# A change to a kernel

A Trainium2 kernel in raw Bass. Each change is traced through the code before it is run; then its result is given, and at the end why.

## The inputs

From the reference program:

~~~python
D_MODEL = 1024
BATCH = 1
SEQ = 256
DEPTH = 1
DEC_BATCH = 8
DEC_SEQ = 4
PAST_LEN = 1024
PAGE_SIZE = 128
NSA_HEADS = 8
NSA_KV_HEADS = 2
NSA_GROUP = NSA_HEADS // NSA_KV_HEADS
NSA_DH = 64
CMP_BLOCK = 32
CMP_STRIDE = 16
CMP_HIDDEN = 128
SLC_BLOCK = 64
SLC_TOPK = 16
WINDOW = 512
Q_BLOCK = 128
HG_HEADS = 4
HG_DK = 128
HG_DV = 128
HG_CHUNK = 64
N_EXPERTS = 32
TOP_K = 4
D_EXPERT = D_MODEL
SWIGLU_LIMIT = 7.0
SWIGLU_ALPHA = 1.702
EPS = 1e-6
NEG_INF = -1e30
FORCE_SCORE = 1e4
Q_W = NSA_HEADS * NSA_DH
KV_W = NSA_KV_HEADS * NSA_DH
NSA_GATE_W = 3 * NSA_HEADS
HG_QK_W = HG_HEADS * HG_DK
HG_V_W = HG_HEADS * HG_DV
SPLIT_SIZES = (Q_W, KV_W, KV_W, KV_W, KV_W, KV_W, KV_W, NSA_GATE_W, HG_QK_W, HG_QK_W, HG_V_W, HG_V_W, D_MODEL, D_MODEL)
IN_W = sum(SPLIT_SIZES)
kernel_name = 'nsa_hgrn2_gated_moe_decode_step'
~~~

The reference program's inputs, by name, type and shape:

~~~text
x_prompt: float32 [1, 256, 1024]
x_sample: float32 [8, 4, 1024]
c_prompt: float32 [1, 1024]
c_sample: float32 [8, 1024]
cache_cmp: float32 [1, 80, 128, 2, 2, 64]
cache_sel: float32 [1, 80, 128, 2, 2, 64]
state_win: float32 [1, 8, 512, 2, 2, 64]
state_hgrn: float32 [1, 8, 4, 128, 128]
page_table: int32 [8, 8]
w_ada: float32 [1, 1024, 6144]
b_ada: float32 [1, 6144]
norm_mix_pre: float32 [1, 1024]
norm_mix_post: float32 [1, 1024]
norm_ffn_pre: float32 [1, 1024]
norm_ffn_post: float32 [1, 1024]
w_in: float32 [1, 1024, 5400]
cmp_pe: float32 [1, 2, 32, 64]
cmp_w1: float32 [1, 2, 2048, 128]
cmp_w2: float32 [1, 2, 128, 64]
hg_lb_logits: float32 [2, 512]
hg_norm: float32 [1, 128]
w_branch_a: float32 [1, 512, 1024]
w_branch_b: float32 [1, 512, 1024]
w_out: float32 [1, 1024, 1024]
w_router: float32 [1, 1024, 32]
b_router: float32 [1, 32]
w_up: float32 [1, 32, 1024, 2048]
b_up: float32 [1, 32, 2048]
w_down: float32 [1, 32, 1024, 1024]
b_down: float32 [1, 32, 1024]
~~~

## The kernel

This version passes the check below. Parts that the changes do not touch are left out, as marked.

~~~python
from contextlib import ExitStack
import numpy as np
import concourse.bass as bass
from concourse import mybir
F32 = mybir.dt.float32
I32 = mybir.dt.int32
U32 = mybir.dt.uint32
ALU = mybir.AluOpType
ACT = mybir.ActivationFunctionType
AX = mybir.AxisListType.X
P = 128
D = 1024
KD = D // P
TP, NB, TS = 256, 8, 4
NS = NB * TS
PAST, PAGE = 1024, 128
NPG = PAST // PAGE
G, R, DH, H = 2, 4, 64, 8
WIN = 512
NCMP = PAST // 16 - 1
NCMP_P = TP // 16 - 1
# ... lines 22 to 26 left out
for _n, _w in (("q", 512), ("kc", 128), ("vc", 128), ("ks", 128), ("vs", 128), ("kw", 128), ("vw", 128), ("gn", 24),
               ("hq", 512), ("hf", 512), ("hi", 512), ("hg", 512), ("ga", 1024), ("gb", 1024)):
    OFF[_n] = IN_W
    IN_W += _w
ZW = OFF["ga"]
NZ = -(-ZW // 512)
# ... lines 33 to 38 left out
SEL_W = PAST + NS
# ... lines 40 to 45 left out
def _put(name, a):
    t = np.zeros((P, a.shape[1]), np.float32)
    t[:a.shape[0]] = a
    CONSTS[name] = (sum(x.shape[1] for x in _cat), a.shape[1])
    _cat.append(t)
def const_table():
    _cat.clear()
    p = np.arange(P)
    _put("ident", np.eye(P))
    _put("pages", (p[:, None] == (p // 16)[None, :]) * 1.0)
    _put("p16", (p % 16)[:, None])
    _put("tri", (p[:, None] <= p[None, :]) * 1.0)
    _put("stri", (p[:, None] < p[None, :]) * 1.0)
    dist = P + p[:, None] - np.arange(2 * P)[None, :]
    _put("nd", np.where(dist >= 0, -dist, FAR))
    for i in range(2):
        dist = i * P + p[:, None] - (16 * np.arange(16)[None, :] + 31)
        _put(f"ndc{i}", np.where(dist >= 0, -dist, FAR))
    _put("rowv", np.stack([(p >= 31) * 1.0, np.ones(P)], 1))
# ... lines 65 to 70 stand in the diff
    _put("slot1", np.broadcast_to(np.arange(1, SLOT + 1), (P, SLOT)))
    _put("chunk0", np.broadcast_to(SLOT * np.arange(NCHUNK) - 1, (P, NCHUNK)))
    rb, rr, rt = p // 16, (p // 4) % 4, p % 4
    _put("rdiag", (rr[:, None] == np.arange(4)[None, :]) * 1.0)
    _put("expand", (np.arange(NS)[:, None] == (rb * TS + rt)[None, :]) * 1.0)
    _put("gsum", ((rb[:, None] == rb[None, :]) & (rt[:, None] == rt[None, :])) * 1.0)
    _put("slope", np.stack([2.0 ** -(g * R + rr + 1.0) for g in range(G)], 1))
    qpos = PAST + rt
    nb, nt = np.arange(NS) // TS, np.arange(NS) % TS
    new = np.where((nb[None, :] == rb[:, None]) & (nt[None, :] <= rt[:, None]),
                   -(rt[:, None] - nt[None, :]).astype(np.float64), FAR)
    at = np.arange(PAST)
    _put("ndsel", np.concatenate([-(qpos[:, None] - (8 * (at % P) + at // P)[None, :]), new], 1))
    at = np.arange(WIN)
    d = qpos[:, None] - (PAST - WIN + 4 * (at % P) + at // P)[None, :]
    _put("ndwin", np.concatenate([np.where(d < WIN, -d, FAR), new], 1))
    _put("ndcs", -(qpos[:, None] - (16 * np.arange(64)[None, :] + 31)))
    return np.concatenate(_cat, 1).astype(np.float32)
# ... lines 89 to 102 stand in the diff
RING_AT = {s: n for n, s in enumerate(RING)}
def slab_at(i):
    return i % 3
# ... lines 106 to 108 left out
UNITS = [(i, branch, g) for i in range(2) for branch in range(3) for g in range(G)]
# ... lines 110 to 114 left out
        before = [s for s in after_ if s in todo]
# ... lines 116 to 157 left out
        for half in range(2):
# ... lines 159 to 166 left out
        for n, (s, (engine, us, before)) in enumerate(todo.items()):
# ... lines 168 to 173 left out
        engine, us, _ = todo.pop(s)
# ... lines 175 to 180 left out
def build(nc, A, O):
    with ExitStack() as ctx:
        arena_w = 53200
        arena = ctx.enter_context(nc.sbuf_tensor("arena", [P, arena_w], F32))
        banks = [ctx.enter_context(nc.psum_tensor(f"bank{i}", [P, 512], F32)) for i in range(8)]
        sems = {}
        def S(name):
            name = STEP_OF[name][0] if name in STEP_OF else name
            if name not in sems:
                sems[name] = ctx.enter_context(nc.semaphore(name))
            return sems[name]
        def after(eng, name):
            eng.wait_ge(S(name), STEP_OF[name][1])
        place = {"at": 0}
        def take(n, *shape):
            a = place["at"]
            place["at"] = a + n
            assert place["at"] <= arena_w, place["at"]
            return view(a, n, *shape)
        def view(a, n, *shape):
            v = arena[:, a:a + n]
            if len(shape) == 2:
                v = v.rearrange("p (a b) -> p a b", b=shape[1])
            elif len(shape) == 3:
                v = v.rearrange("p (a b c) -> p a b c", b=shape[1], c=shape[2])
            elif len(shape) == 4:
                v = v.rearrange("p (a b c d) -> p a b c d", b=shape[1], c=shape[2], d=shape[3])
            return v
        ctab = take(CONST.shape[1])
        def C(name, rows=P, r0=0):
            o, w = CONSTS[name]
            return ctab[r0:r0 + rows, o:o + w]
        ident = C("ident")
        x_at = place["at"]
        x = take(3 * D, 3, D)
        mod = take(8 * P, 8, P)
        mod0 = take(4 * P, 4, P)
        gate_rows = take(2 * D, 2, D)
        mod_rows_at = place["at"]
        mod_rows = take(4 * D, 2, 2, D)
        ones = take(P)
        wr = take(KD * E, KD, E)
        br = take(E)
# ... lines 224 to 230 stand in the diff
        sm = {"at": 0}
        def tiny(n):
            a = sm["at"]
# ... lines 234 to 241 left out
        sg_gate = tiny(3 * 24).rearrange("p (a b) -> p a b", b=24)
# ... lines 243 to 248 left out
        pconst = tiny(2)
# ... lines 250 to 260 left out
        z = take(3 * ZW, 3, ZW)
        gates = take(2 * KD * (TP + NS), NGATE, TP + NS)
# ... lines 263 to 271 left out
        bada = view(misc, 8 * P, 8, P)
# ... lines 273 to 276 left out
        peT = view(misc + 10 * P + KD * 32 + 4 * P, 32)
        prow = view(misc + 10 * P + KD * 32 + 4 * P + 64, 2 * P, 2, P)
        raw_at = arena_w - 4096
# ... lines 280 to 286 stand in the diff
        sel_raw = [view(slab0 + 4096 * ((b // 2 + 1) % 3) + 2048 * (b % 2) if b < 6 else gates_at + 2048 * (b - 6), 2048, 8, 256)
                   for b in range(NB)]
        sSs_at = kept + 2048
        sSs = view(sSs_at, 2 * SEL_W, 2, SEL_W)
        pTs_at = sSs_at + 2 * SEL_W
# ... lines 292 to 297 stand in the diff
        h_rows = mod.rearrange("p a b -> p (a b)")
        dram = {}
        def internal(name, shape):
# ... lines 301 to 318 left out
        NC_ALL = NB * NCMP + NCMP_P
        gate_at = x_at + 3 * D + 12 * P
        kcT = view(gate_at, 520)
        vcb = view(gate_at + 520, 9 * P, 9, P)
        w2 = view(gate_at + 520 + 9 * P, 2 * DH, 2, DH)
        w1 = view(mod_rows_at, 4 * D, 32, P)
# ... lines 325 to 342 left out
        gl = ftake(3 * 512, 3, 512)
        lb = mod0.rearrange("p a b -> p (a b)")
# ... lines 345 to 393 left out
        bias = view(mod_rows_at, 2 * D)
# ... lines 395 to 410 left out
        def _(sp):
            sp.dma_start(ctab[:, 0:FIRST], A["const"][:, 0:FIRST]).then_inc(S("ld_const0"), 16)
            sp.dma_start(pt8[0:NPG], A["page_table"].rearrange("b n -> n b"), allow_slow_non_contiguous=True).then_inc(S("ld_pt8"), 16)
# ... lines 414 to 421 left out
            for v in range(2):
                sp.dma_start(w1[DH * v:DH * v + DH], A["cmp_w1"][0, v].rearrange("(s d) h -> d s h", d=DH)).then_inc(S("ld_w1"), 16)
# ... lines 424 to 438 left out
            for j in range(4):
                src = A["b_ada"][0].rearrange("(n j c) -> j n c", j=4, c=P)[j, 4:12]
                sp.dma_start(bada[32 * j:32 * j + 32], src.unsqueeze(0).broadcast_to([32, 8, P])).then_inc(S("ld_bada"), 16)
# ... lines 442 to 454 left out
            sp.wait_ge(S("mod_v"), 12)
            sp.dma_start(arena[:, kept:kept + 2 * 1024].rearrange("p (b c) -> p b c", b=2),
                         A["state_win"][0, 6:8].rearrange("b (p s) k g d -> p b (s k g d)", s=4)).then_inc(S("ld_win2"), 16)
            sp.wait_ge(S("zin_a"), NZ)
            sp.wait_ge(S("zin_v"), NZ)
# ... lines 460 to 472 left out
            sp.dma_start(lb, A["hg_lb_logits"][0:1].broadcast_to([P, 512])).then_inc(S("ld_hg"), 16)
# ... lines 474 to 565 left out
        def _(pe):
# ... lines 567 to 569 left out
            mm(banks[6][:, 0:NB], C("pages", NPG), pt_f[0:NPG], start=True, stop=True).then_inc(S("idx_ps"), 1)
# ... lines 571 to 573 left out
            last.then_inc(S("sct_ps"), 1)
            pe.wait_ge(S("ld_pe"), 48)
            nc.tensor.transpose(banks[4][:, 0:32], pe_rows[0:32], ident[0:32, 0:32])
            nc.tensor.transpose(banks[4][:, 64:88], brow[0:24], ident[0:24, 0:24]).then_inc(S("peT_ps"), 1)
# ... lines 578 to 599 left out
            def position_terms():
                after(pe, "peT")
                pe.wait_ge(S("hT"), 3)
                for s in range(32):
                    for v in range(2):
                        half = slice(DH * v, DH * v + DH)
                        last = mm(banks[6 + v][0:1, 0:P], peT[half, s:s + 1], w1[half, s], start=s == 0, stop=s == 31)
                last.then_inc(S("prow_ps"), 1)
# ... lines 608 to 610 left out
                last.then_inc(S("pconst_ps"), 1)
            def convolve(g):
                for s in range(32):
                    for v in range(2):
                        half = slice(DH * v, DH * v + DH)
                        src = kvT[half, g, s % 16].rearrange("p (b c) -> p b c", c=64)[:, :, s // 16:s // 16 + NCMP]
                        last = mm(banks[2 * g + v][:, 0:NB * NCMP], w1[half, s], src, start=s == 0, stop=s == 31)
# ... lines 618 to 624 stand in the diff
                for k in range(KD):
                    for j in range(4):
                        last = mm(bank[32 * j:32 * j + 32, 0:P], scT[:, k], slabs[slab_at(i)][:, k, P * j:P * j + P],
                                  start=k == 0, stop=k == KD - 1)
                last.then_inc(S("slab_used"), 1)
            for q in range(4):
                pe.wait_ge(S(f"pair_out{q}"), NB)
            pe.wait_ge(S("ld_w1"), 48)
            convolve(0)
            after(pe, "peT")
# ... lines 635 to 647 stand in the diff
                for g in range(2):
                    last = mm(banks[4 + b // 4][0:NCMP, P * (b % 4) + DH * g:P * (b % 4) + DH * g + DH],
                              geT[:, 1, g, NCMP * b:NCMP * b + NCMP], w2[:, 1], start=True, stop=True)
            last.then_inc(S("comp_ps"), 1)
            def sample_inputs():
                pe.wait_ge(S("zin_a"), 3)
                pe.wait_ge(S("zin_v"), 3)
                pe.wait_ge(S("mod_v"), 11)
# ... lines 656 to 659 left out
                last.then_inc(S("sq_ps"), 1)
                pe.wait_ge(S("mod_v"), 12)
# ... lines 662 to 664 left out
                last.then_inc(S("own_ps"), 1)
            def compressed_scores():
                after(pe, "sq")
                after(pe, "own_T")
                for g in range(G):
                    for b in range(NB):
                        mm(banks[7 * g][32 * (b // 2):32 * (b // 2) + 32, 0:NCMP], qb(g, b),
                           kcT[DH * g:DH * g + DH, NCMP * b:NCMP * b + NCMP], start=b % 2 == 0, stop=b % 2 == 1)
                for g in range(G):
                    last = mm(banks[7 * g][:, 320:320 + 2 * NS], qf[DH * g:DH * g + DH].rearrange("p b r t -> p (b r t)"),
                              knT[DH * g:DH * g + DH].rearrange("p n t -> p (n t)"), start=True, stop=True)
                after(pe, "sg_gate")
                mm(banks[0][:, 400:424], C("expand", NS), sg_gate[0:NS, 2], start=True, stop=True).then_inc(S("score_ps"), 1)
                pe.wait_ge(S("zin_a"), NZ - 1)
# ... lines 679 to 686 stand in the diff
                for g in range(2):
                    mm(banks[4][DH * g:DH * g + DH, 160:160 + NCMP_P], w2[:, 0], geTo[:, 0, g, 0:NCMP_P], start=True, stop=True)
                for g in range(2):
                    last = mm(banks[5][0:NCMP_P, 160 + DH * g:160 + DH * g + DH], geTo[:, 1, g, 0:NCMP_P], w2[:, 1],
                              start=True, stop=True)
                last.then_inc(S("own_comp"), 1)
            def importance():
                after(pe, "imp")
                pe.wait_ge(S("zin_a"), NZ)
                pe.wait_ge(S("zin_v"), NZ)
                mm(banks[2][:, 0:32], C("gsum"), imp, start=True, stop=True).then_inc(S("imp_ps"), 1)
            qb = lambda g, b: qz[DH * g:DH * g + DH, 32 * b:32 * b + 32]
            four = lambda b: slice(32 * (b // 2), 32 * (b // 2) + 32)
            def to_ring(what, n):
# ... lines 701 to 705 left out
                else:
                    pe.wait_ge(S("zin_v"), NZ - 1)
                    pe.wait_ge(S("zin_a"), NZ - 1)
                return banks[6 + at % 2]
            def window_keys(b):
                pe.wait_ge(S("ld_win" if b < 6 else "ld_win2"), 16)
                bank = to_ring("win", b)
                for s in range(4):
                    last = nc.tensor.transpose(bank[:, P * s:P * s + P], win_raw[b][:, s, 0:P], ident)
                last.then_inc(S("tr_ps"), 1)
            def window_scores(b):
                pe.wait_ge(S("tr"), RING_AT["win", b] + 1)
                if b == 0:
                    pe.wait_ge(S("zin_a"), NZ)
                    pe.wait_ge(S("zin_v"), NZ)
                for g in range(G):
                    last = mm(banks[1 + 2 * g][four(b), :], qb(g, b), kTb[b % 2][DH * g:DH * g + DH, 0:512],
                              start=b % 2 == 0, stop=b % 2 == 1)
                last.then_inc(S("score_b"), 1)
            def selected_keys(b):
                pe.wait_ge(S(f"ld_raw{b}" if b < 4 else f"ld_sel{b}"), 48 if b < 4 else 16)
                for half in range(2):
                    bank = to_ring("sel", 2 * b + half)
# ... lines 729 to 731 left out
            def selected_scores(b):
                pe.wait_ge(S("tr"), RING_AT["sel", 2 * b + 1] + 1)
                if b == 0:
                    pe.wait_ge(S("scores_in"), 1)
                    after(pe, "own_a")
                for c in range(2):
                    for g in range(G):
                        last = mm(banks[2 - g + 2 * c][four(b), :], qb(g, b), kTb[b % 2][DH * g:DH * g + DH, 512 * c:512 * c + 512],
                                  start=b % 2 == 0, stop=b % 2 == 1)
                last.then_inc(S("score_b"), 1)
            def probs_T(what, n, done):
                pe.wait_ge(S("probs"), done)
                bank = to_ring(what, n)
                src, w, tiles = {"cmp": (sSc, NCMP, 1), "win_p": (sSw, WIN_W, 5), "sel_p": (sSs, SEL_W, 9)}[what]
                for t in range(2 * n, min(2 * n + 2, tiles)):
                    c = min(P, w - P * t)
                    for g in range(G):
                        last = nc.tensor.transpose(bank[0:c, 256 * (t % 2) + P * g:256 * (t % 2) + P * g + P],
# ... lines 750 to 752 left out
            def compressed_values():
                pe.wait_ge(S("tr"), RING_AT["cmp", 0] + 1)
                after(pe, "own_v")
                for b in range(NB):
                    last = mm(out_of(b), pTs[0:NCMP, 0, b], vcb[0:NCMP, b], start=True, stop=False)
# ... lines 758 to 766 left out
                            last = mm(out_of(b), pTs[0:NS, t, b], zc(2, new, P), start=False, stop=what == "sel_p")
                if 2 * n + 1 >= tiles:
                    last.then_inc(S("pv_ps"), 1)
# ... lines 770 to 776 stand in the diff
                    if n == 11:
                        sample_inputs()
                    continue
# ... lines 780 to 786 left out
                def columns(k, c, w):
                    if n == 0:
                        return slab[:, k].rearrange("p (g r d) -> p r g d", g=G, r=R)[:, c // P:(c + w) // P]
# ... lines 790 to 797 left out
                        wj = min(P, w - P * j)
                        last = mm(b2[32 * j:32 * j + 32, 0:wj], hT[:, k, 2 * P:2 * P + NS], columns(k, P * j, wj),
                                  start=first, stop=final)
# ... lines 801 to 810 stand in the diff
            window_scores(1)
            window_keys(3)
            compressed_values()
# ... lines 814 to 831 left out
            pe.wait_ge(S("zin_a"), NZ)
            pe.wait_ge(S("zin_v"), NZ)
            for i in range(2):
                bank = to_ring("pq", 2 * i)
                for r in range(R):
                    last = nc.tensor.transpose(bank[:, P * r:P * r + P], z[:, i, P * r:P * r + P], ident)
                last.then_inc(S("tr_ps"), 1)
                bank = to_ring("pq", 2 * i + 1)
                for n, name in enumerate(("ks", "kw")):
                    last = nc.tensor.transpose(bank[:, P * n:P * n + P], zc(i, name, P), ident)
# ... lines 842 to 989 left out
            for n in range(8):
                h, half = n // 2, n % 2
# ... lines 992 to 1038 left out
            last.then_inc(S("lg_ps"), 1)
# ... lines 1040 to 1049 left out
            last.then_inc(S("cnt_ps"), 1)
            after(pe, "nch")
            mm(banks[4][:, 0:E], nchT[0:E], C("stri", E)[:, 0:E], start=True, stop=True)
            mm(banks[4][:, E:2 * E], nchT[0:E], C("tri", E)[:, 0:E], start=True, stop=True).then_inc(S("base_ps"), 1)
# ... lines 1054 to 1110 left out
        def _(act):
            fn = nc.scalar.activation
            act.wait_ge(S("ld_c"), 32)
            after(act, "zeroed")
            fn(sc32[0:1 + NB], c9[0:1 + NB], ACT.Silu).then_inc(S("silu_c"), 1)
            def root_mean_square(i, seq):
                r = ROWS[i]
                act.wait_ge(S("ss"), seq + 1)
                fn(rt_[0:r, i:i + 1], ss[0:r, i:i + 1], ACT.Sqrt, bias=eps_t[0:r], scale=1.0 / D).then_inc(S("rms"), 1)
# ... lines 1120 to 1126 left out
            for b in range(NB):
                for q in (0, 2):
                    act.wait_ge(S("pair_ps"), 4 * b + q + 1)
                    nc.scalar.copy(tokens_of(b, q, 0), groups_of(banks[q], 0))
                    nc.scalar.copy(tokens_of(b, q, 1), groups_of(banks[q], 1)).then_inc(S(f"pair_out{q}"), 1)
# ... lines 1132 to 1135 left out
            after(act, "pconst")
            for g in range(G):
                act.wait_ge(S("pre_ps"), g + 1)
                for v in range(2):
                    fn(geT[:, v, g, 0:NB * NCMP], banks[2 * g + v][:, 0:NB * NCMP], ACT.Gelu_apprx_tanh, bias=pconst[:, v:v + 1]
                       ).then_inc(S("gelu"), 1)
            after(act, "comp_ps")
            nc.scalar.copy(kcT[:, 0:NB * NCMP], banks[7][:, 0:NB * NCMP]).then_inc(S("comp_a"), 1)
            def exps(src, width, groups, seq):
                act.wait_ge(S("s_max"), seq)
                for g in groups:
                    last = fn(src[:, g, 0:width], src[:, g, 0:width], ACT.Exp, bias=sa_max[:, g:g + 1], accum_out=sa_sum[:, g:g + 1])
                last.then_inc(S("s_exp"), 1)
            def in_place(name, w, func, done):
                act.wait_ge(S("zin_v"), done)
                act.wait_ge(S("zin_a"), done)
                o = OFF[name]
                fn(z[:, 0:2, o:o + w], z[:, 0:2, o:o + w], func)
                return fn(z[0:NS, 2, o:o + w], z[0:NS, 2, o:o + w], func)
            for n in range(NZ):
                w = min(512, ZW - 512 * n)
                b0, b1, b2 = (banks[1 + 3 * (n % 2) + v] for v in range(3))
                act.wait_ge(S("slab_used"), SLABS.index(("w", n)) + 1)
                last = nc.scalar.copy(z[:, 0, 512 * n:512 * n + w], b0[:, 0:w])
                for j in range(0, -(-w // P), 2):
                    wj = min(P, w - P * j)
                    last = nc.scalar.copy(z[0:32, 2, 512 * n + P * j:512 * n + P * j + wj], b2[32 * j:32 * j + 32, 0:wj])
                last.then_inc(S("zin_a"), 1)
                if n == 3:
                    act.wait_ge(S("zin_v"), 3)
                    act.wait_ge(S("zin_a"), 3)
                    fn(sg_gate[:, 0:2], z[:, 0:2, OFF["gn"]:OFF["gn"] + 24], ACT.Sigmoid)
                    fn(sg_gate[0:NS, 2], zc(2, "gn", 24), ACT.Sigmoid).then_inc(S("sg_gate"), 1)
                if n == 5:
# ... lines 1170 to 1182 stand in the diff
                return banks[6 + at % 2]
            def keys_out(what, b, half):
                bank = from_ring(what, b if what == "win" else 2 * b + half)
# ... lines 1186 to 1188 left out
                nc.scalar.copy(kTb[b % 2][:, 512 * half:512 * half + 512], bank[:]).then_inc(S("tr"), 1)
            def probs_out(what, n, used):
                bank = from_ring(what, n)
                if used:
                    act.wait_ge(S("pv_ps"), used)
                rows, last_rows, tiles = {"cmp": (P, NCMP, 1), "win_p": (P, NS, 5), "sel_p": (P, NS, 9)}[what]
                for t in range(2 * n, min(2 * n + 2, tiles)):
                    c = last_rows if t == tiles - 1 else rows
                    last = nc.scalar.copy(pTs[0:c, t].rearrange("p b (g c) -> p g b c", g=G),
                                          bank[0:c, 256 * (t % 2):256 * (t % 2) + 256].rearrange("p (g b c) -> p g b c", g=G, b=NB))
# ... lines 1199 to 1204 stand in the diff
            for b in range(2):
                keys_out("sel", b, 0)
                keys_out("sel", b, 1)
# ... lines 1208 to 1214 left out
            fn(lb, lb, ACT.Sigmoid).then_inc(S("lb"), 1)
# ... lines 1216 to 1218 left out
            for i in range(2):
                bank = from_ring("pq", 2 * i)
                fn(qT[:, :, P * i:P * i + P], bank[:].rearrange("p (r t) -> p r t", r=R), ACT.Copy, scale=0.125).then_inc(S("tr"), 1)
                bank = from_ring("pq", 2 * i + 1)
                nc.scalar.copy(kT[:, :, P * i:P * i + P], bank[:, 0:256].rearrange("p (n t) -> p n t", n=2)).then_inc(S("tr"), 1)
# ... lines 1224 to 1228 left out
            nc.scalar.copy(o_ev[:, 0], banks[0][:, 0:P]).then_inc(S("oS"), 1)
            for n in range(2):
                bank = from_ring("out", n)
                for g in range(G):
                    last = nc.scalar.copy(onT[DH * g:DH * g + DH, :, 256 + 16 * n:272 + 16 * n].rearrange("p r (b t) -> p r b t", t=TS),
                                          bank[DH * g:DH * g + DH, 0:P].rearrange("p (b g r t) -> p g r b t", b=4, g=G, r=R)[:, g])
                last.then_inc(S("tr"), 1)
            def exps_of(u):
                i, branch, g = UNITS[u]
                width = P * (i + 1) if branch else NCMP_P
                act.wait_ge(S("p_max"), u + 1)
                for r in range(R):
                    at = R * (u % 2) + r
                    last = fn(sP[u % 2][:, r, 0:width], sP[u % 2][:, r, 0:width], ACT.Exp, bias=pr_max[:, at:at + 1],
                              accum_out=pr_sum[:, at:at + 1])
                last.then_inc(S("p_exp"), 1)
            def probs_T_out(u, t):
# ... lines 1246 to 1249 left out
                nc.scalar.copy(pTp[u % 2][0:n, t], banks[2][0:n, :].rearrange("p (r t) -> p r t", r=R)).then_inc(S("ppT"), 1)
# ... lines 1251 to 1257 left out
            fn(gl[0:NS, 2], zc(2, "hf", 512), ACT.Ln).then_inc(S("gl"), 1)
# ... lines 1259 to 1268 left out
            def hgrn_inputs_out(i):
# ... lines 1270 to 1276 left out
                nc.scalar.copy(hkT, banks[6][:].rearrange("p (h t) -> p h t", h=HH)).then_inc(S("hg_cp"), 1)
                act.wait_ge(S("hg_cp"), i + 1)
                fn(ebT, bT, ACT.Exp).then_inc(S("ebT"), 1)
            def hgrn_decays(i, h):
                act.wait_ge(S("hd"), HH * i + h + 1)
                fn(dks[h % 2], dks[h % 2], ACT.Exp)
                fn(dqs[h % 2], dqs[h % 2], ACT.Exp).then_inc(S("he"), 1)
            def hgrn_end_decays(i):
                act.wait_ge(S("kd_d"), i + 1)
                fn(dks[0][:, 0:4], dks[0][:, 0:4], ACT.Exp).then_inc(S("kd_e"), 1)
            def hgrn_keys_out(i):
                act.wait_ge(S("kh_ps"), i + 1)
                nc.scalar.copy(kh, banks[6][:]).then_inc(S("kh"), 1)
            def hgrn_result_out(i):
# ... lines 1291 to 1293 left out
                nc.scalar.copy(oh, banks[5][:].rearrange("p (h v) -> p h v", h=HH)).then_inc(S("oh_cp"), 1)
            def gates_out(j):
                act.wait_ge(S("gate_ps"), j + 1)
                nc.scalar.copy(gates[:, j], banks[7][:, 0:TP + NS]).then_inc(S("gate_out"), 1)
# ... lines 1298 to 1311 left out
            fn(sb_[:, 5], sb_[:, 0], ACT.Exp, scale=-1.0).then_inc(S("ebT"), 1)
            act.wait_ge(S("kd_d"), 3)
            fn(sb_[:, 6], sb_[:, 6], ACT.Exp).then_inc(S("kd_e"), 1)
            act.wait_ge(S("kh_ps"), 3)
            nc.scalar.copy(kh_s[0:NS], banks[6][0:NS, :]).then_inc(S("kh"), 1)
            act.wait_ge(S("gate_out"), NGATE)
            fn(gates, gates, ACT.Sigmoid).then_inc(S("gate_sig"), 1)
            act.wait_ge(S("o_ps"), 2 * HH + 1)
            nc.scalar.copy(oh_s[0:NS], banks[5][0:NS, :].rearrange("p (h v) -> p h v", h=HH)).then_inc(S("oh_cp"), 1)
# ... lines 1321 to 1342 left out
            for i in range(3):
                r = ROWS[i]
                act.wait_ge(S("top"), i + 1)
                fn(wts[0:r, i], top8[0:r, 0:4], ACT.Exp, bias=negtop[0:r], accum_out=wsum[0:r]).then_inc(S("wexp"), 1)
# ... lines 1347 to 1351 left out
            nc.scalar.copy(xr, banks[5][:]).then_inc(S("xr"), 1)
            act.wait_ge(S("xcT_ps"), 1)
            nc.scalar.copy(xcT_half, by_half).then_inc(S("xcT"), 1)
            with act.Fori(0, n_chunks) as c:
                act.wait_ge(S("gate"), c + 1)
                fn(sg, gt, ACT.Sigmoid, scale=1.702).then_inc(S("sig"), 1)
                act.wait_ge(S("xr_ps"), c + 2)
                nc.scalar.copy(xr, banks[5][:]).then_inc(S("xr"), 1)
                act.wait_ge(S("xcT_ps"), c + 2)
                nc.scalar.copy(xcT_half, by_half).then_inc(S("xcT"), 1)
                act.wait_ge(S("piece_used"), c * 12 + 12)
                act.wait_ge(S("st_yc"), c * 32)
                nc.scalar.copy(yc, banks[4][:]).then_inc(S("yc"), 1)
            act.wait_ge(S("st_yc"), n_chunks * 32)
            nc.scalar.copy(gathered, eps_t).then_inc(S("all_out"), 1)
# ... lines 1367 to 1369 left out
        def _(dve):
# ... lines 1371 to 1377 left out
            V.tensor_copy(pt_f[0:NPG], pt8[0:NPG]).then_inc(S("pt_f"), 1)
            after(dve, "idx_ps")
            dve.wait_ge(S("ld_const0"), 16)
            link(dve, "dve", V.scalar_tensor_tensor(idx_f, banks[6][:, 0:NB], 16.0, C("p16").broadcast_to([P, NB]), ALU.mult, ALU.add))
            V.tensor_copy(idxu, idx_f).then_inc(S("idx"), 1)
            after(dve, "sct_ps")
            V.tensor_copy(scT, banks[7][:, 0:KD * 32].rearrange("p (k r) -> p k r", r=32)).then_inc(S("sct"), 1)
            after(dve, "peT_ps")
# ... lines 1386 to 1399 left out
            for b in range(NB):
                for q in (1, 3):
                    dve.wait_ge(S("pair_ps"), 4 * b + q + 1)
                    V.tensor_copy(tokens_of(b, q, 0), groups_of(banks[q], 0))
# ... lines 1404 to 1410 stand in the diff
                        last = V.tensor_copy(prow[0:1, v], banks[6 + v][0:1, 0:P])
                    last.then_inc(S("prow"), 1)
# ... lines 1413 to 1419 stand in the diff
            shift, scale = modT[:, 0:8], modT[:, 8:16]
            link(dve, "dve", V.scalar_tensor_tensor(scale, scale, 1.0, biasT[:, 16:24].unsqueeze(2).broadcast_to([P, 8, 32]),
                                                    ALU.add, ALU.mult))
# ... lines 1423 to 1430 left out
            after(dve, "comp_ps")
            V.tensor_copy(vcb[0:NCMP, 0:4], banks[4][0:NCMP, :].rearrange("p (b c) -> p b c", b=4))
            V.tensor_copy(vcb[0:NCMP, 4:8], banks[5][0:NCMP, :].rearrange("p (b c) -> p b c", b=4)).then_inc(S("comp_v"), 1)
            link(dve, "dve", V.tensor_copy(ss[:, 3:4], eps_t))
# ... lines 1435 to 1440 stand in the diff
                                                 banks[0][:, 0:P].rearrange("p (r b t) -> p r b t", r=R, b=NB), 0.125, None, ALU.mult))
                pair = qz.rearrange("p (b c) -> p b c", c=64)
                twos = qf.rearrange("p (b u) r t -> p b u (r t)", u=2)
                V.tensor_copy(pair[:, :, 0:16], twos[:, :, 0])
                V.tensor_copy(pair[:, :, 48:64], twos[:, :, 1])
                V.tensor_copy(knT, banks[0][:, P:P + 2 * NS].rearrange("p (n t) -> p n t", n=2)).then_inc(S("sq"), 1)
# ... lines 1447 to 1453 stand in the diff
                return V.scalar_tensor_tensor(dst, nd, C("slope")[:, g:g + 1], bank, ALU.mult, ALU.add)
            def compressed_softmax():
                after(dve, "score_ps")
                for g in range(G):
                    last = biased(sSc[:, g, 0:NCMP], g, C("ndcs")[:, 0:NCMP], banks[7 * g][:, 0:NCMP])
                link(dve, "dve", last)
                link(dve, "dve", V.tensor_reduce(sa_coef, sSc[:, :, 0:NCMP], AX, ALU.max))
                V.tensor_scalar(sa_max, sa_coef, -1.0, None, ALU.mult).then_inc(S("s_max"), 1)
                for g in range(G):
                    biased(sSs[:, g, PAST:], g, C("ndsel")[:, PAST:], banks[7 * g][:, 320:320 + NS])
                link(dve, "dve", V.tensor_tensor(sa_gate3.rearrange("p (a r) -> p a r", r=R),
                                                 banks[0][:, 400:424].rearrange("p (a r) -> p a r", r=R),
                                                 C("rdiag").unsqueeze(1).broadcast_to([P, 6, R]), ALU.mult))
# ... lines 1467 to 1469 left out
                for g in range(G):
                    last = V.tensor_scalar(sSc[:, g, 0:NCMP], sSc[:, g, 0:NCMP], sa_coef[:, g:g + 1], None, ALU.mult)
                link(dve, "dve", last)
                imp3 = imp.rearrange("p (g j) -> p g j", g=G)
                for g in range(G):
# ... lines 1475 to 1489 stand in the diff
                    V.tensor_tensor(mod[:, n - 4], banks[7 * (n % 2)][:, 0:P], bada[:, n - 4], ALU.add).then_inc(S("mod_v"), 1)
                    if n == 11:
# ... lines 1492 to 1500 left out
                if n == NZ - 2:
                    compressed_softmax()
            after(dve, "own_comp")
            V.tensor_copy(vcb[0:NCMP_P, 8], banks[5][0:NCMP_P, 160:160 + P]).then_inc(S("own_v"), 1)
            dve.wait_ge(S("ld_wn"), 16 * 12)
            dve.wait_ge(S("mod_v"), 12)
            V.tensor_tensor(mod[:, 0:2], mod[:, 0:2], wn[:, 0:2], ALU.mult)
            V.scalar_tensor_tensor(mod[:, 4:6], mod[:, 4:6], 1.0, wn[:, 2:4], ALU.add, ALU.mult)
            V.tensor_tensor(mod[:, 6:8], mod[:, 6:8], wn[:, 4:6], ALU.mult).then_inc(S("mod_w"), 1)
            for g in range(G):
                last = V.tensor_scalar(sSw[:, g, 0:WIN], C("ndwin")[:, 0:WIN], C("slope")[:, g:g + 1], None, ALU.mult)
            link(dve, "dve", last)
            link(dve, "dve", V.tensor_reduce(sa_new, sSw[:, :, WIN:], AX, ALU.max))
            after(dve, "imp_ps")
            impg3 = impg.rearrange("p (g j) -> p g j", g=G)
            cand3 = cand.rearrange("p (g j) -> p g j", g=G)
            link(dve, "dve", V.tensor_copy(impg, banks[2][:, 0:32]))
            link(dve, "dve", V.tensor_reduce(lowest, impg3[:, :, 0:14], AX, ALU.min))
            for g in range(G):
                last = V.scalar_tensor_tensor(cand3[:, g, 0:14], impg3[:, g, 0:14], lowest[:, g:g + 1], C("jp1")[:, 1:15],
# ... lines 1521 to 1523 left out
            for g in range(G):
                last = V.tensor_scalar(dmask[:, 16 * g:16 * g + 16], C("jp1"), dropj[:, g:g + 1], -1e30, ALU.is_equal, ALU.mult)
# ... lines 1526 to 1554 left out
            V.tensor_tensor(lb, lb, oml, ALU.subtract).then_inc(S("lb_d"), 1)
# ... lines 1556 to 1562 left out
            V.tensor_tensor(hf2, hf2, lb[0:NS], ALU.add).then_inc(S("f"), 1)
# ... lines 1564 to 1626 left out
                V.tensor_tensor(src[0:r], src[0:r], zc(i, "hg", 512).rearrange("p (h v) -> p h v", h=HH), ALU.mult
                                ).then_inc(S("oh"), 1)
# ... lines 1629 to 1651 left out
            def hgrn_masked(i, h):
# ... lines 1653 to 1655 left out
                V.tensor_tensor(att, banks[4][:, 0:P], C("tri"), ALU.mult).then_inc(S("att"), 1)
# ... lines 1657 to 1683 left out
            V.tensor_tensor(vm[0:NS], zc(2, "hi", 512).unsqueeze(1).broadcast_to([NS, NB, 512]),
                            C("bmask", NS).unsqueeze(2).broadcast_to([NS, NB, 512]), ALU.mult).then_inc(S("vm"), 1)
# ... lines 1686 to 1697 left out
            V.tensor_tensor(att_s[0:NS], banks[4][0:NS, 0:P].rearrange("p (h t) -> p h t", h=HH),
                            C("bt32", NS).unsqueeze(1).broadcast_to([NS, HH, NS]), ALU.mult).then_inc(S("att"), 1)
# ... lines 1700 to 1705 left out
            for n in range(8):
                h, half = n // 2, n % 2
# ... lines 1708 to 1818 left out
        def _(pool):
# ... lines 1820 to 1831 left out
            for b in range(6):
                if b % 2 == 0:
                    pool.wait_ge(S("slab_used"), len(SLABS) - 2 + b // 2)
                gather_selected(b)
            after(pool, "mod_w")
            for j in range(4):
                at = modd.rearrange("r (n j c) -> j r n c", j=4, c=P)[j]
                pool.dma_start(at[0:1], mod[32 * j:32 * j + 1]).then_inc(S("st_mod"), 16)
# ... lines 1840 to 1847 left out
            half = rows.shape[1] // 2
# ... lines 1849 to 1891 left out
~~~

## The check

Each version is built for the chip and then run in the instruction-level simulator with its race detector on. The run must end, and the outputs must be finite and agree with the reference within bounds. A version can fail by a data race, a semaphore race, a deadlock, NaN or inf, wrong values, a read of memory that it has not written, or a refusal by the build. The simulator fills memory that was never written with NaN and refuses most reads of bytes that still belong to an earlier tile.

## Change 1, to the kernel above

~~~diff
--- before.py
+++ after.py
@@ -65,6 +65,7 @@
     b32 = np.arange(NS) // TS
     same = b32[:, None] == b32[None, :]
     _put("bt32", (same & (np.arange(NS)[:, None] <= np.arange(NS)[None, :])) * 1.0)
+    _put("stack32", (p[:, None] % NS == np.arange(NS)[None, :]) * 1.0)
     _put("bmask", (b32[:, None] == np.arange(NB)[None, :]) * 1.0)
     _put("jp1", np.broadcast_to(np.arange(1, 17), (P, 16)))
     _put("iota", np.broadcast_to(np.arange(E), (P, E)))
@@ -89,14 +90,15 @@
 CONST = const_table()
 FIRST = 2 * P + 1
 STEPS = {
-    "pe_step": ('idx_ps', 'sct_ps', 'peT_ps', 'prow_ps', 'pconst_ps', 'modT_ps', 'comp_ps', 'sq_ps', 'own_ps', 'score_ps', 'own_pre', 'own_comp', 'imp_ps', 'lg_ps', 'cnt_ps', 'base_ps'),
-    "act_step": ('silu_c', 'comp_a', 'sg_gate', 'hf_sig', 'own_a', 'lb', 'gl', 'gate_sig', 'all_out'),
+    "pe_step": ('idx_ps', 'sct_ps', 'peT_ps', 'prow_ps', 'pconst_ps', 'modT_ps', 'comp_ps', 'sq_ps', 'own_ps', 'score_ps', 'own_part', 'own_pre', 'own_comp', 'imp_ps', 'lg_ps', 'cnt_ps', 'base_ps'),
+    "act_step": ('silu_c', 'comp_a', 'sg_gate', 'hf_sig', 'own_parts', 'own_a', 'lb', 'gl', 'gate_sig', 'all_out'),
     "dve_step": ('zeroed', 'zero_t', 'pt_f', 'idx', 'sct', 'peT', 'prow', 'pconst', 'comp_v', 'affine', 'sq', 'own_T', 'imp', 'own_v', 'mod_w', 'lb_d', 'f', 'hk', 'vm', 's_free', 's_kq', 'onS', 'nch', 'tab'),
 }
-SLABS = [("a", n) for n in range(4)] + [("w", 0), ("a", 4), ("a", 5), ("w", 1)]
-for _n in range(6, 9):
-    SLABS += [("a", _n), ("w", _n - 4)]
-SLABS += [("a", 9), ("a", 10), ("a", 11), ("w", NZ - 2), ("w", NZ - 1)]
+SLABS = [("a", n) for n in range(6)] + [("w", 0)]
+for _n in range(6, 10):
+    SLABS += [("a", _n), ("w", _n - 5)]
+SLABS += [("a", 10), ("a", 11), ("w", NZ - 2), ("w", NZ - 1)]
+FRONT = 6
 RING = ([("win", 0), ("win", 1), ("cmp", 0)] + [("win", b) for b in range(2, NB)] + [("sel", n) for n in range(6)]
         + [("win_p", t) for t in range(3)] + [("sel", n) for n in range(6, 2 * NB)] + [("pq", n) for n in range(4)]
         + [("sel_p", t) for t in range(5)] + [("out", n) for n in range(2)])
@@ -224,7 +226,7 @@
         tab = take(3 * E).bitcast(I32)
         rowu = take(12).bitcast(U32)
         zero_t = take(P)
-        take(NB * NPG)
+        take(NB * NPG - NS)
         pt8 = take(NB).bitcast(I32)
         idxu = take(NB).bitcast(U32)
         small = take(768)
@@ -280,7 +282,7 @@
         assert misc + 10 * P + KD * 32 + 4 * P + 64 + 2 * P <= raw_at
         raw = [view(raw_at + 2048 * i if i < 2 else slab0 + 2 * 4096 + 2048 * (i - 2), 2048, 8, 256) for i in range(4)]
         geT = view(raw_at, 4 * 520, 2, 2, 520)
-        kvTo = view(raw_at + 4 * 520, 2 * 16 * 16, 2, 16, 16)
+        kvTo = view(raw_at + 4 * 520 - 8, 2 * 16 * 16 + 8)
         gates_at = n_t + 3 * ZW
         kept = misc + 448
         win_raw = [view(gates_at + 1024 * b if b < 6 else kept + 1024 * (b - 6), 1024, 4, 256) for b in range(NB)]
@@ -292,6 +294,7 @@
         pTs = view(pTs_at, 9 * 256, 9, NB, 32)
         oml = view(pTs_at + 6 * 256, 512)
         geTo = view(pTs_at + 8 * 256, 64, 2, 2, 16)
+        parts = view(pTs_at + 7 * 256, 2 * P, 2, P)
         sSc = view(pTs_at + 9 * 256, 128, 2, 64)
         assert pTs_at + 9 * 256 + 128 <= arena_w
         wn = view(raw_at + 4 * 520 + 512, 6 * P, 6, P)
@@ -618,7 +621,7 @@
                 last.then_inc(S("pre_ps"), 1)
             def modulation(i):
                 n = SLABS[i][1]
-                bank = banks[4 + n % 2] if n < 4 else banks[7 * (n % 2)]
+                bank = banks[4 + n % 2] if n < FRONT else banks[7 * (n % 2)]
                 pe.wait_ge(S(f"ld_slab{slab_at(i)}"), 16 * slab_use(i))
                 if n >= 2:
                     pe.wait_ge(S("mod_v"), n - 1)
@@ -635,13 +638,15 @@
             for n in range(3):
                 modulation(n)
             position_terms()
-            modulation(3)
+            for n in range(3, FRONT):
+                modulation(n)
             for n in range(4):
                 pe.wait_ge(S("mod_v"), n + 1)
                 last = nc.tensor.transpose(banks[6][:, P * n:P * n + P], mod0[:, n], ident)
             last.then_inc(S("modT_ps"), 1)
             convolve(1)
             pe.wait_ge(S("gelu"), 4)
+            pe.wait_ge(S("mod_v"), FRONT)
             for g in range(2):
                 mm(banks[7][DH * g:DH * g + DH, 0:NB * NCMP], w2[:, 0], geT[:, 0, g, 0:NB * NCMP], start=True, stop=True)
             for b in range(NB):
@@ -679,8 +684,14 @@
                 pe.wait_ge(S("zin_v"), NZ - 1)
                 for s in range(32):
                     for v in range(2):
-                        last = mm(banks[4 + v][:, P:P + 2 * NCMP_P], w1[DH * v:DH * v + DH, s],
-                                  kvTo[DH * v:DH * v + DH, :, s % 16, s // 16:s // 16 + NCMP_P], start=s == 0, stop=s == 31)
+                        half = slice(DH * v, DH * v + DH)
+                        last = mm(banks[4 + v][32 * (s % 4):32 * (s % 4) + 32, 0:P], kvTo[half, 32 * (s % 16) + s // 16:32 * (s % 16) + s // 16 + 32],
+                                  w1[half, s], start=s < 4, stop=s >= 28)
+                last.then_inc(S("own_part"), 1)
+            def own_sums():
+                after(pe, "own_parts")
+                for v in range(2):
+                    last = mm(banks[4 + v][:, 256:256 + NS], parts[:, v], C("stack32"), start=True, stop=True)
                 last.then_inc(S("own_pre"), 1)
             def own_values():
                 pe.wait_ge(S("gelu"), 6)
@@ -770,7 +781,7 @@
             after(pe, "affine")
             after(pe, "comp_a")
             after(pe, "comp_v")
-            for i in range(4, len(SLABS)):
+            for i in range(FRONT, len(SLABS)):
                 what, n = SLABS[i]
                 if what == "a":
                     modulation(i)
@@ -801,10 +812,11 @@
                 last.then_inc(S("slab_used"), 1)
                 if n == NZ - 2:
                     compressed_scores()
-            own_values()
+            own_sums()
             for b in range(2):
                 window_keys(b)
             importance()
+            own_values()
             probs_T("cmp", 0, 1)
             window_scores(0)
             window_keys(2)
@@ -1170,13 +1182,14 @@
                     in_place("hq", 512, ACT.Silu, 4)
                     in_place("hf", 512, ACT.Sigmoid, 5).then_inc(S("hf_sig"), 1)
                     exps(sSc, NCMP, (0, 1), 1)
-                    after(act, "own_pre")
+                    after(act, "own_part")
                     for v in range(2):
-                        fn(geTo[:, v, :, 0:NCMP_P], banks[4 + v][:, P:P + 2 * NCMP_P].rearrange("p (g c) -> p g c", g=G),
-                           ACT.Gelu_apprx_tanh, bias=pconst[:, v:v + 1]).then_inc(S("gelu"), 1)
-            after(act, "own_comp")
-            nc.scalar.copy(kcT[:, NB * NCMP:NC_ALL], banks[4][:, 160:160 + NCMP_P]).then_inc(S("own_a"), 1)
-            in_place("hg", 512, ACT.Silu, NZ)
+                        last = nc.scalar.copy(parts[:, v], banks[4 + v][:, 0:P])
+                    last.then_inc(S("own_parts"), 1)
+            after(act, "own_pre")
+            for v in range(2):
+                fn(geTo[:, v], banks[4 + v][:, 256:256 + NS].rearrange("p (g c) -> p g c", g=G),
+                   ACT.Gelu_apprx_tanh, bias=pconst[:, v:v + 1]).then_inc(S("gelu"), 1)
             def from_ring(what, n):
                 at = RING_AT[what, n]
                 act.wait_ge(S("tr_ps"), at + 1)
@@ -1199,6 +1212,9 @@
                 last.then_inc(S("tr"), 1)
             for b in range(2):
                 keys_out("win", b, 0)
+            after(act, "own_comp")
+            nc.scalar.copy(kcT[:, NB * NCMP:NC_ALL], banks[4][:, 160:160 + NCMP_P]).then_inc(S("own_a"), 1)
+            in_place("hg", 512, ACT.Silu, NZ)
             probs_out("cmp", 0, 0)
             for b in range(2, NB):
                 keys_out("win", b, 0)
@@ -1404,7 +1420,7 @@
                     V.tensor_copy(tokens_of(b, q, 1), groups_of(banks[q], 1)).then_inc(S(f"pair_out{q}"), 1)
                 if 1 <= b <= 2:
                     normed_rows(b)
-            for n in range(4):
+            for n in range(FRONT):
                 if n == 3:
                     after(dve, "prow_ps")
                     for v in range(2):
@@ -1413,7 +1429,11 @@
                     after(dve, "pconst_ps")
                     V.tensor_copy(pconst, banks[7][:, 256:258]).then_inc(S("pconst"), 1)
                 dve.wait_ge(S("slab_used"), n + 1)
-                V.tensor_copy(mod0[:, n], banks[4 + n % 2][:, 0:P]).then_inc(S("mod_v"), 1)
+                if n < 4:
+                    V.tensor_copy(mod0[:, n], banks[4 + n % 2][:, 0:P]).then_inc(S("mod_v"), 1)
+                else:
+                    dve.wait_ge(S("ld_bada"), 64)
+                    V.tensor_tensor(mod[:, n - 4], banks[4 + n % 2][:, 0:P], bada[:, n - 4], ALU.add).then_inc(S("mod_v"), 1)
             after(dve, "modT_ps")
             fresh = banks[6][:].rearrange("p (n r) -> p n r", r=32)
             link(dve, "dve", V.tensor_tensor(modT, fresh, biasT[:, 0:16].unsqueeze(2).broadcast_to([P, 16, 32]), ALU.add))
@@ -1435,6 +1455,7 @@
             V.tensor_copy(ss[:, 3:4], eps_t).then_inc(S("affine"), 1)
             def sample_inputs():
                 V.memset(imp, 0.0)
+                V.memset(kvTo[:, 512:], 0.0)
                 link(dve, "dve", V.memset(qz, 0.0))
                 after(dve, "sq_ps")
                 link(dve, "dve", V.tensor_scalar(qf.rearrange("p b r t -> p r b t"),
@@ -1447,7 +1468,7 @@
                 after(dve, "own_ps")
                 for v in range(2):
                     for g in range(G):
-                        last = V.tensor_copy(kvTo[DH * v:DH * v + DH, g],
+                        last = V.tensor_copy(kvTo[DH * v:DH * v + DH, 0:512].rearrange("p (s g c) -> p g s c", g=G, c=16)[:, g],
                                              banks[7][DH * g:DH * g + DH, 256 * v:256 * v + 256].rearrange("p (c s) -> p s c", s=16))
                 last.then_inc(S("own_T"), 1)
             def biased(dst, g, nd, bank):
@@ -1475,15 +1496,14 @@
                     last = V.tensor_reduce(imp3[:, g, 0:14], sSc[:, g, 4:60].rearrange("p (j s) -> p j s", s=4), AX, ALU.add)
                 link(dve, "dve", last)
                 V.tensor_tensor(imp3[:, :, 0:14], imp3[:, :, 0:14], sSc[:, :, 3:56:4], ALU.add).then_inc(S("imp"), 1)
-                after(dve, "own_pre")
+                after(dve, "own_part")
                 for g in range(G):
                     biased(sSw[:, g, WIN:], g, C("ndwin")[:, WIN:], banks[7 * g][:, 320 + NS:320 + 2 * NS])
                 after(dve, "imp")
                 for g in range(G):
                     last = V.tensor_scalar(sSc[:, g, 0:NCMP], sSc[:, g, 0:NCMP], sa_gate[:, g:g + 1], None, ALU.mult)
                 last.then_inc(S("probs"), 1)
-            dve.wait_ge(S("ld_bada"), 64)
-            for i in range(4, len(SLABS)):
+            for i in range(FRONT, len(SLABS)):
                 what, n = SLABS[i]
                 dve.wait_ge(S("slab_used"), i + 1)
                 if what == "a":
~~~

### Trace

1. The diff, in its order.
   - Constants: adds `stack32`, 32 columns wide.
   - STEPS: `own_part` goes before `own_pre` in `pe_step`; `own_parts` goes before `own_a` in `act_step`.
   - SLABS is reordered, with `FRONT = 6`.
   - The unnamed pad shrinks by NS = 32 words.
   - `kvTo` becomes flat, 520 words, starting 8 words lower. `parts` is a new view of 256 words over `pTs` tile 7.
   - PE: `modulation` uses banks 4/5 for n < 6; six slabs run up front; a wait `mod_v >= FRONT` is added before the compression outputs.
   - PE: the own convolution goes into four quadrants of banks 4/5, and `own_sums` folds them with `stack32`. The tail order becomes `own_sums`, `window_keys` 0 and 1, `importance`, `own_values`.
   - ACT: copies to `parts`, runs the Gelu after `own_pre`, and moves `own_a` and the `hg` Silu below the first two `keys_out`.
   - DVE: the front loop runs to 6, `kvTo`'s tail is cleared, `own_T` copies use the new layout, and `own_pre` becomes `own_part`.

2. SLABS. ZW = 512 + 768 + 24 + 2048 = 3352, so NZ = 7. The new list has 6 a + w0 = 7 entries, then a6,w1 a7,w2 a8,w3 a9,w4 = 15, then a10, a11, w5, w6 = 19. The old list also had 19. The w slabs keep ascending order and the a slabs 0 to 11 each occur once, so the DVE `slab_used` waits at i+1 stay matched.

3. Front modulation. n=2 waits `mod_v >= 1`, n=3 waits 2, n=5 waits 4. DVE produces these after `slab_used` 1 to 4, and its n == 3 branch waits `prow_ps` and `pconst_ps`, which PE issues in `position_terms` before slab 3. No cycle appears. Slabs 4 and 5 use banks 4 and 5. The compression matmuls write those banks afterwards, and `pe.wait_ge(S("mod_v"), FRONT)` orders them behind DVE's last read. For n=4 and 5, DVE writes `mod[:, 0:2]`, the memory of `h_rows`; slab 4 follows `pe.wait_ge(S("hT"), 3)`, so the row transposes are over. The DVE wait on `ld_bada` moved earlier; the sync queue's waits ahead of that load are left out.

4. `kvTo` layout. Column is 32*s + 16*g + c. The DVE destination `"p (s g c) -> p g s c"` sliced at g is [64, 16, 16], equal to the source shape. PE at s=0 reads 0:32, at s=17 reads 33:65, at s=31 reads 481:513. Column 512 is outside the 512 copied ones; `V.memset(kvTo[:, 512:], 0.0)` writes it earlier on DVE than `own_T`. Only row c=15 of each group takes the foreign element, and readers use 0:15. The read is closed.

5. Does the lower start damage `geT`? `geT`'s last row holds columns 0 to 519 and only 0:504 is written or read. The 8 shared words are 512 to 519. The end, raw_at+2080-8+520 = raw_at+2592, is exactly where `wn` begins. No overlap with live bytes.

6. Convolution output. Each matmul has K=64, M=32, N=128 and lands in quadrant s%4. `start=s < 4` starts each quadrant once, at s=0..3, and `stop=s >= 28` ends each. The Trainium skill's PSUM page states that the first matmul's clearing covers the bank times the quadrants written, so the four groups do not disturb each other. The two v row tiles use different banks, which avoids the row-tile collision. `parts[:, v]` [128,128] against `stack32` [128,32] sums rows p%32 into [128 hidden, 32], as the Gelu expects. K=128 and M=128 are legal.

7. `parts` covers pTs_at+1792 to +2048, half of `oml`. The `oml` writers are left out; its printed use comes after DVE waits `own_comp`. `pTs` tile 7 is written by `sel_p`, later on ACT. The absolute position against `wn` needs left-out allocations. The added constants and trimmed pad cancel: +32 - 32 = 0 words.

8. The DVE wait moved from `own_pre` to `own_part`. It precedes reads of banks 0 and 7 at columns 352:384, written under `score_ps`, already awaited. The convolution is over at `own_part`. How `to_ring` guards bank 7 for ring index 1 is left out.

9. Shared step counters. `after(eng, name)` waits for `S(name)`, one semaphore per engine, at `STEP_OF[name][1]`. All names of `pe_step` increment the same semaphore by 1, so a name is met by its position in the tuple, whichever instruction increments it. The new tuple gives idx_ps 1, sct_ps 2, peT_ps 3, prow_ps 4, pconst_ps 5, modT_ps 6, comp_ps 7, sq_ps 8, own_ps 9, score_ps 10, own_part 11, own_pre 12, own_comp 13, imp_ps 14. Does PE issue them in that order?

10. PE's tail: the convolution increments to 11. `own_sums` increments to 12. `window_keys` increments `tr_ps`, a separate semaphore. `importance()` comes next, and its `.then_inc(S("imp_ps"), 1)` raises `pe_step` to 13. Only then does `own_values()` run, and `last.then_inc(S("own_comp"), 1)` raises it to 14. Before the change `own_values` preceded `importance`, matching the tuple. The diff swaps the calls but leaves `'own_comp', 'imp_ps'` in the old order.

11. Consequence on ACT. After the two `keys_out`, `after(act, "own_comp")` waits for 13, which the importance matmul supplies. ACT then copies `banks[4][:, 160:160 + NCMP_P]` to `kcT`. PE writes exactly those columns in `own_values`, issued after that increment. PE's only wait there is `gelu >= 6`, already behind ACT on its own queue, so it does not hold PE until the copy ends. Nothing orders the write and the read.

12. Consequence on DVE. `after(dve, "own_comp")` also passes at 13, then reads `banks[5][0:NCMP_P, 160:160 + P]` into `vcb`, while PE writes these with `geTo` and `w2`. It is unordered too. The later `after(dve, "imp_ps")` waits for 14, after importance, so no hang arises. Could another wait cover the gap? DVE's intervening waits are `slab_used`, `zin` and `own_comp`; ACT's are `tr_ps` 1 and 2, both issued by PE before `own_values`. None does.

13. ACT's tuple: hf_sig, own_parts, own_a, lb are issued in that order, so it stays consistent.

14. Weighing. Layout, quadrants and slab order hold. The swapped steps leave PE writes of banks 4 and 5 unordered with ACT's and DVE's reads on every schedule, a PSUM conflict. The Trainium skill's PSUM page also names a TensorE write beside such a read in one bank and quadrant as a collision. The increments come from one engine in order, so the wait is met by one definite but wrong increment; the expected report is a data race, ahead of wrong compressed keys and values.

Verdict before the run: it fails with a data race (chance of passing: 4 in 100).

### Result

The version failed with a data race.

~~~text
PsumBankConflict: PSUM bank conflict (core 0): DVE READ(bank5) and the earlier Activation READ(bank5) both use PSUM bank 5, partitions 0-31, and nothing orders them: the earlier instruction is Activation instruction #80 and engine DVE is only synchronized with Activation instructions through #78.
Prior Instruction I-4373 : ACT Activation out=[dt.float32@arena_set+52847:[[53200, 128], [1, 32]]] in=[dt.float32@bank5_set+256:[[512, 128], [1, 32]], dt.float32@arena_set+14699:[[53200, 128], [1, 1]], 1, 0] func=ActivationFunctionType.Gelu_apprx_tanh  update:S[gelu]++1
Current Instruction I-5040 : DVE TensorCopy wait:S[pe_step]>=13 out=[dt.float32@arena_set+9115:[[53200, 15], [1, 128]]] in=[dt.float32@bank5_set+160:[[512, 15], [1, 128]]]  update:S[dve_step]++1
~~~

## Trying a fix

Steps 9, 10 and 12 found it. I-5040 is DVE's `vcb` copy from bank 5, passing at `pe_step` 13, which `importance` supplies. Instruction I-4373 is the v=1 Gelu; only `own_values`' `gelu` wait orders it before DVE. The tuple must list `imp_ps` before `own_comp`.

~~~diff
--- before.py
+++ after.py
@@ -91,5 +91,5 @@
 FIRST = 2 * P + 1
 STEPS = {
-    "pe_step": ('idx_ps', 'sct_ps', 'peT_ps', 'prow_ps', 'pconst_ps', 'modT_ps', 'comp_ps', 'sq_ps', 'own_ps', 'score_ps', 'own_part', 'own_pre', 'own_comp', 'imp_ps', 'lg_ps', 'cnt_ps', 'base_ps'),
+    "pe_step": ('idx_ps', 'sct_ps', 'peT_ps', 'prow_ps', 'pconst_ps', 'modT_ps', 'comp_ps', 'sq_ps', 'own_ps', 'score_ps', 'own_part', 'own_pre', 'imp_ps', 'own_comp', 'lg_ps', 'cnt_ps', 'base_ps'),
     "act_step": ('silu_c', 'comp_a', 'sg_gate', 'hf_sig', 'own_parts', 'own_a', 'lb', 'gl', 'gate_sig', 'all_out'),
     "dve_step": ('zeroed', 'zero_t', 'pt_f', 'idx', 'sct', 'peT', 'prow', 'pconst', 'comp_v', 'affine', 'sq', 'own_T', 'imp', 'own_v', 'mod_w', 'lb_d', 'f', 'hk', 'vm', 's_free', 's_kq', 'onS', 'nch', 'tab'),
~~~

`own_comp` becomes 14, so ACT and DVE read banks 4 and 5 only after `own_values`, which itself follows both Gelus; `imp_ps` becomes 13, already passed when DVE asks for it. The total stays the same. DVE's `own_v` now also waits behind `window_keys` and `importance`, whose printed waits form no cycle with it. The main risk is a second fault in left-out lines, such as the `oml` writers or `to_ring`'s guard of bank 7. Chance of passing: 84 in 100.

The patched version passed the check.

The run confirms that the swapped names close the race; the patched version was not run on a chip. The patch cures the fault and gives up no part of the change. Swapping the calls back would also fit the tuple, but would undo the new order of PE's tail. The forecast's "now also waits behind `window_keys` and `importance`" holds only against the kernel before change 1: the failing version's count 13 already came after both. What the patch adds is the wait for `own_values`.

## Why change 1 failed

`S(name)` is one semaphore per engine, and `after` waits for the name's place in `STEPS`, so the tuple has to follow the issue order. Before the change, `own_values` ran ahead of `importance`, and its wait for the Gelus also put DVE's read behind ACT's.

The Trainium skill's PSUM page says that reads by two engines of one bank and quadrant at once collide and mostly return wrong data. By the code, ACT and DVE may also copy before PE writes. On a chip the outputs could be wrong; the failing version was not run on one.

The trace in hindsight. The forecast was right. Steps 9 and 10 decided it. Step 12 is inexact: "DVE's intervening waits are `slab_used`, `zin` and `own_comp`" names `zin`, on which DVE does not wait, and omits others, `own_part` and `imp` in `compressed_softmax` among them; none of them covers the gap, so its conclusion holds. Steps 11, 12 and 14 name PE writes against ACT and DVE reads; the message names ACT's Gelu read against DVE's read, a pair that the trace did not list, from the same wrong count. The PE pairs are unordered by the code but unreported. The patched version has neither. Its pass settles for the simulator the left-out doubts of step 3 (`ld_bada`), step 7 (`oml`, placement) and step 8 (`to_ring`).

To carry over. When calls that increment a shared step counter are reordered, compare the new issue order with the tuple that assigns each name its count. Then ask which other engine's reads a prematurely met wait used to order through the producer's own waits.
